# A change to a kernel

A Trainium2 kernel in Tile. Each change is traced through the code before it is run; then its result is given, and at the end why.

## The inputs

From the reference program:

~~~python
D_MODEL = 1024
BATCH = 1
SEQ = 1024
DEPTH = 2
HEAD_DIM = 64
A_Q_HEADS = 8
A_KV_HEADS = 2
A_GROUP = A_Q_HEADS // A_KV_HEADS
WINDOW = 128
BLOCK = 128
B_HEADS = 8
A_WIDTH = A_Q_HEADS * HEAD_DIM
A_KV_WIDTH = A_KV_HEADS * HEAD_DIM
B_WIDTH = B_HEADS * HEAD_DIM
ATTN_WIDTH = A_WIDTH + B_WIDTH
ATTN_SPLITS = (A_WIDTH, A_KV_WIDTH, A_KV_WIDTH, B_WIDTH, B_WIDTH, B_WIDTH, B_HEADS, ATTN_WIDTH)
ATTN_IN = sum(ATTN_SPLITS)
REL_BUCKETS = 32
REL_MAX_EXACT = 16
REL_MAX_DIST = 128
LRU_WIDTH = D_MODEL
LRU_BLOCKS = 8
LRU_BLOCK_W = LRU_WIDTH // LRU_BLOCKS
CONV_WIDTH = 4
LRU_C = 8.0
N_ATTN_LAYERS = (DEPTH + 1) // 2
N_LRU_LAYERS = DEPTH // 2
EPS = 1e-6
kernel_name = "hybrid_swa_fox_rglru_adaln"
_drawn_inputs = setup_inputs
def setup_inputs(seed: int = 0) -> dict:
    key = jax.random.key(seed)
    ks = jax.random.split(key, 22)
    nrm = lambda k, shape, s: jax.random.normal(k, shape, jnp.float32) * s
    a0 = jax.random.uniform(ks[19], (N_LRU_LAYERS, LRU_WIDTH), jnp.float32, 0.9, 0.999) ** (1.0 / LRU_C)
    return {
        "x": nrm(ks[0], (BATCH, SEQ, D_MODEL), 1.0),
        "c": nrm(ks[1], (BATCH, D_MODEL), 1.0),
        "rel_bias": nrm(ks[2], (REL_BUCKETS, A_Q_HEADS), 0.2),
        "norm_g": 1.0 + nrm(ks[3], (DEPTH, D_MODEL), 0.05),
        "ada_w": nrm(ks[4], (DEPTH, D_MODEL, 3 * D_MODEL), 0.3 * D_MODEL ** -0.5),
        "ada_b": nrm(ks[5], (DEPTH, 3 * D_MODEL), 0.02),
        "attn_w_in": nrm(ks[6], (N_ATTN_LAYERS, D_MODEL, ATTN_IN), D_MODEL ** -0.5),
        "attn_sinks": nrm(ks[7], (N_ATTN_LAYERS, A_Q_HEADS), 0.5),
        "attn_b_f": jax.random.uniform(ks[8], (N_ATTN_LAYERS, B_HEADS), jnp.float32, 1.0, 4.0),
        "attn_w_out": nrm(ks[9], (N_ATTN_LAYERS, ATTN_WIDTH, D_MODEL), ATTN_WIDTH ** -0.5),
        "lru_w_in": nrm(ks[10], (N_LRU_LAYERS, D_MODEL, 2 * LRU_WIDTH), D_MODEL ** -0.5),
        "lru_conv_w": nrm(ks[11], (N_LRU_LAYERS, CONV_WIDTH, LRU_WIDTH), CONV_WIDTH ** -0.5),
        "lru_conv_b": nrm(ks[12], (N_LRU_LAYERS, LRU_WIDTH), 0.02),
        "lru_w_a": nrm(ks[13], (N_LRU_LAYERS, LRU_BLOCKS, LRU_BLOCK_W, LRU_BLOCK_W), LRU_BLOCK_W ** -0.5),
        "lru_b_a": nrm(ks[14], (N_LRU_LAYERS, LRU_WIDTH), 0.02),
        "lru_w_x": nrm(ks[15], (N_LRU_LAYERS, LRU_BLOCKS, LRU_BLOCK_W, LRU_BLOCK_W), LRU_BLOCK_W ** -0.5),
        "lru_b_x": nrm(ks[16], (N_LRU_LAYERS, LRU_WIDTH), 0.02),
        "lru_lambda": jnp.log(a0) - jnp.log1p(-a0),
        "lru_w_out": nrm(ks[17], (N_LRU_LAYERS, LRU_WIDTH, D_MODEL), LRU_WIDTH ** -0.5),
        "final_g": 1.0 + nrm(ks[18], (D_MODEL,), 0.05),
    }
def setup_inputs(seed=0):
    import zlib
    import numpy as np
    out = dict(_drawn_inputs(seed))
    spreads = {}
    factors = {'rel_bias': 8.0,
     'norm_g': 7.075,
     'ada_b': 2.854,
     'attn_sinks': 200.0,
     'attn_b_f': 3.761,
     'lru_conv_b': 4.899,
     'lru_b_a': 42.905,
     'lru_b_x': 36.412}
    for name, (base, spread) in spreads.items():
        noise = np.random.default_rng([zlib.crc32(name.encode()), seed]).standard_normal(out[name].shape)
        drawn = base * np.exp(spread * noise) if base else spread * noise
        out[name] = __import__('jax').numpy.asarray(drawn.astype(out[name].dtype))
    for name, factor in factors.items():
        out[name] = (out[name] * factor).astype(out[name].dtype)
    return out
~~~

## The kernel

This version passes the check below. Parts that the changes do not touch are left out, as marked.

~~~python
import collections
import math
from contextlib import ExitStack, contextmanager, nullcontext
import numpy as np
import concourse.bass as bass
import concourse.tile as tile
from concourse import mybir
from concourse.masks import make_identity
from concourse._compat import with_exitstack
F32 = mybir.dt.float32
F32R = mybir.dt.float32r
AF = mybir.ActivationFunctionType
ALU = mybir.AluOpType
PSUM = bass.MemoryType.PSUM
WARM = 6
EARLY = 12
NS = 5
FIRST = 18
AHEAD = 4
RUN = 32
P = 128
S = 1024
D = 1024
KT = D // P
HALF = 512
NB = S // P
BIG = 3.0e38
EPS = 1e-6
C_C, C_G0, C_G1, C_FG = 0, 8, 16, 24
C_AB0, C_AB1 = 32, 56
C_CW, C_CB, C_BA, C_BX, C_LAM = 80, 112, 120, 128, 136
NCOL = 144
T_AK, T_AQ, T_GATE, T_BQ, T_BK, T_BV = 0, 1, 5, 13, 17, 21
def r32(ap):
    return ap.bitcast(F32)
# ... lines 36 to 59 left out
):
# ... lines 61 to 63 left out
        def __init__(self, name, engine):
            self.name, self.engine = name, engine
        def __getattr__(self, op):
            issue = getattr(self.engine, op)
            def traced(*args, **kw):
                ins = issue(*args, **kw)
                if self.name in ordered:
                    tc.keep_in_program_order(ins)
                return ins
            return traced
    @contextmanager
    def paced(name):
        ordered.add(name)
        yield
        ordered.discard(name)
    act, dve, gp = Queue("act", nc.scalar), Queue("dve", nc.vector), Queue("gp", nc.gpsimd)
    pe, sync = Queue("pe", nc.tensor), Queue("sync", nc.sync)
    ALL = {"act", "dve", "gp", "pe", "sync"}
    def copy(out, in_, scale=1.0):
        act.activation(out, in_, AF.Copy, scale=scale)
    def mul(eng, out, a, b):
        eng.tensor_tensor(out=out, in0=a, in1=b, op=ALU.mult)
    def add(eng, out, a, b):
        eng.tensor_tensor(out=out, in0=a, in1=b, op=ALU.add)
    def sub(eng, out, a, b):
        eng.tensor_tensor(out=out, in0=a, in1=b, op=ALU.subtract)
# ... lines 90 to 92 left out
    const = ctx.enter_context(tc.tile_pool(name="const", bufs=1))
    wp = ctx.enter_context(tc.tile_pool(name="wp", bufs=1))
    hl = ctx.enter_context(tc.tile_pool(name="hl", bufs=1))
    dram = ctx.enter_context(tc.tile_pool(name="dram", bufs=1, space=bass.MemoryType.DRAM))
    psA = ctx.enter_context(tc.tile_pool(name="psA", bufs=2, space=PSUM))
    psB = ctx.enter_context(tc.tile_pool(name="psB", bufs=2, space=PSUM))
    start = ctx.enter_context(ExitStack())
    psX = [start.enter_context(tc.tile_pool(name="psX", bufs=1, space=PSUM))]
    def ps_mm(name):
        return psA.tile([P, 512], F32, tag="mm", name=name)
    def ps_s(name):
        return psB.tile([P, 512], F32, tag="s", name=name)
    def ps_t(name):
        return psX[0].tile([P, 512], F32, tag="t", name=name)
    def hl_tile(slot, name, dt=F32R):
        return hl.tile([P, KT, HALF], dt, tag=f"hl{slot}", name=name)
    def ps_o(name):
        return psA.tile([P, 512], F32, tag="o", name=name)
    ident = const.tile([P, P], F32, name="ident")
    make_identity(nc, ident)
    ones = const.tile([P, P], F32, name="ones")
    gp.memset(ones, 1.0)
    tiny = const.tile([P, 1], F32, name="tiny")
    gp.memset(tiny, 1e-30)
    tiny2 = const.tile([P, 1], F32, name="tiny2")
    col = const.tile([P, NCOL], F32, name="col")
    sync.dma_start(col, cols)
    nsink = const.tile([P, 8], F32, name="nsink")
    bfb = const.tile([P, 8], F32, name="bfb")
    def log1p_exp_neg_abs(out, z, pool, shape, tag):
        n = [0]
        def t():
            n[0] += 1
            return pool.tile(shape, F32, tag=f"{tag}{n[0]}", name=f"{tag}{n[0]}", bufs=1)
# ... lines 127 to 136 left out
    cact = const.tile([P, KT], F32, name="cact")
    ce = const.tile([P, KT], F32, name="ce")
# ... lines 139 to 145 left out
    gyp = l0.enter_context(tc.tile_pool(name="gyp", bufs=2, reuse_waits="tile"))
    l0a = ctx.enter_context(ExitStack())
    at = l0a.enter_context(tc.tile_pool(name="at", bufs=2, reuse_waits="tile"))
    NP = 4
    BUFS = {"P": NP, "Q": 4, "KH": 3, "KL": 4, "yr": 1}
    def t4(tag, name, dt=F32, bufs=None):
        bufs = bufs or BUFS[tag]
        return at.tile([P, 1024], dt, tag=tag, name=name, bufs=bufs)
    xh = []
    for h in range(2):
        t = gyp.tile([P, KT, HALF], F32, tag="gy", name=f"x_{h}")
        xh.append(t)
    mm = pe.matmul
    def tp(out, in_):
        pe.transpose(out, in_, ident)
    mod = const.tile([P, 2, 24], F32, name="mod")
    gsc = const.tile([P, 2, KT], F32, name="gsc")
    crow = const.tile([P, S], F32, name="crow")
    def mod_dot(t, row, lay, j, initial):
        dve.tensor_tensor_reduce(
            out=t, in0=t, in1=row, op0=ALU.mult, op1=ALU.add, scale=1.0, scalar=initial,
            accum_out=mod[:, lay, j : j + 1],
        )
    def mod_first(c, part):
        j = 8 * part + c
        mod_dot(parts[c][part], crow_ps, 0, j, col[:, C_AB0 + j : C_AB0 + j + 1])
        if part:
            g = col[:, C_G0 + c : C_G0 + c + 1]
            act.activation(gsc[:, 0, c : c + 1], mod[:, 0, j : j + 1], AF.Identity, bias=g, scale=g)
    def scale_of(lay, k0, k1):
        g0 = C_G0 + 8 * lay
        dve.scalar_tensor_tensor(
            out=gsc[:, lay, k0:k1], in0=mod[:, lay, 8 + k0 : 8 + k1], scalar=1.0, in1=col[:, g0 + k0 : g0 + k1],
            op0=ALU.add, op1=ALU.mult,
        )
    def norm_sums(sq, w, name, ps=None):
        psq, steps = sum_steps(sq, w, name, ps)
        for f in steps:
            f()
        return psq
    def sum_steps(sq, w, name, ps=None):
        psq = (ps or ps_t)(f"psq_{name}")
        sq = sq if isinstance(sq, list) else [sq]
        def step(n, i):
            mm(
                psq[:, 2 * i : 2 * i + 2], sq[n][:, i * P : (i + 1) * P], ones[:, 0:2],
                start=(n == 0 and i == 0), stop=(n + 1 == len(sq) and i + 1 == w // P),
            )
        return psq, [lambda n=n, i=i: step(n, i) for n in range(len(sq)) for i in range(w // P)]
    def rstd_of(psq, w, pool, tags, name, ps=None):
        nt = w // P
        v, t = (psq[:, i * P : i * P + 2 * nt] for i in (1, 2))
        y = pool.tile([P, 8], F32, tag="ny", name=f"ny_{name}", bufs=2)[:, : 2 * nt]
# ... lines 199 to 204 left out
        vb = pool.tile([P, nt, P], F32, tag=tags[0], name=f"vb_{name}", bufs=2)
        dve.tensor_copy(vb, v.rearrange("p (i two) -> p i two", two=2)[:, :, 0:1].to_broadcast([P, nt, P]))
        def spread():
            prs = (ps or ps_t)(f"rs_{name}")
            for i in range(nt):
                tp(prs[:, i * P : (i + 1) * P], vb[:, i])
            if ps:
                return prs
            rs = pool.tile([P, w], F32, tag=tags[1], name=f"rsb_{name}", bufs=2)
            copy(rs, prs[:, :w])
            return rs, prs
        return spread
    def modulate_in(h, k, prs):
        x, b = xh[h][:, k], mod[:, 0, k : k + 1]
        dve.scalar_tensor_tensor(out=x, in0=prs, scalar=gsc[:, 0, k : k + 1], in1=x, op0=ALU.mult, op1=ALU.mult)
        act.activation(hh[h][:, k], x, AF.Identity, bias=b)
        act.activation(x, x, AF.Identity, bias=b)
        sub(gp, hlo[h][:, k], x, r32(hh[h][:, k]))
    def split(raw, hi, lo, eng=gp):
        copy(hi, raw)
        sub(eng, lo, raw, r32(hi))
    def load_w(src, shape, name):
        raw = wp.tile(shape, F32, tag="raw", name=f"raw_{name}", bufs=3)
        sync.dma_start(raw, src)
        return raw
    def split_w(src, shape, name):
        return split_raw(load_w(src, shape, name), shape, name)
    def split_raw(raw, shape, name):
        hi = wp.tile(shape, F32R, tag="whi", name=f"whi_{name}", bufs=4)
        lo = wp.tile(shape, F32R, tag="wlo", name=f"wlo_{name}", bufs=4)
        split(raw, hi, lo)
        return hi, lo
    def load_tile(src, name):
        parts = [split_w(src[:, 4 * i : 4 * i + 4], [P, 4, P], f"{name}_{i}") for i in range(2)]
        return [(parts[k // 4][0][:, k % 4], parts[k // 4][1][:, k % 4]) for k in range(KT)]
    def load_raw(src, name):
        return [(load_w(src[:, 4 * i : 4 * i + 4], [P, 4, P], f"{name}_{i}"), f"{name}_{i}") for i in range(2)]
    def half_of(raw):
        hi, lo = split_raw(raw[0], [P, 4, P], raw[1])
        return [(hi[:, k], lo[:, k]) for k in range(4)]
    pending = collections.deque()
    def gemm(ps, w, xhi, xlo, ks=range(KT), first=True, last=True):
        for k in ks:
            whi, wlo = w[k]
            for i, (a, b) in enumerate(((whi, xhi), (wlo, xhi), (whi, xlo))):
                mm(ps, a, b[:, k], start=(first and k == ks[0] and i == 0), stop=(last and k == ks[-1] and i == 2))
                if pending:
                    pending.popleft()()
    def gemm4(ps, w, xhi, xlo, ks=range(KT), last=True, low_x=False):
        steps = []
        for g in range(0, len(ks), 4):
            three = [[(w[k][0], xhi[:, k]), (w[k][1], xhi[:, k]), (w[k][0], xlo[:, k])] for k in ks[g : g + 4]]
            i, j = (1, 2) if low_x else (2, 1)
            steps += [t[m] for t in three for m in (0, i)] + [t[j] for t in three]
        for n, (a, b) in enumerate(steps):
            mm(ps, a, b, start=(n == 0), stop=(last and n + 1 == len(steps)))
            if pending:
                pending.popleft()()
    hh, hlo = [hl_tile(0, "hh_0")], [hl_tile(1, "hlo_0")]
    def proj(ti, name, use):
        w = load_tile(wt[ti], name)
        for h in range(2):
            ps = ps_mm(f"ps_{name}_{h}")
            gemm(ps, w, hh[h], hlo[h])
            use(h, ps)
    gy = [None, None]
    def use_gate(i, h, ps):
        sg = at.tile([P, HALF], F32, tag="pth", name=f"sg_{i}_{h}")
        act.activation(sg, ps, AF.Sigmoid)
        mul(dve, gy[h][:, i], ps, sg)
    wtags = iter(["KH"] * 3 + ["Q"] * 4 + ["KL"] * 2 + ["yr"])
    def start_tile(name):
        return t4(next(wtags), name, F32R)
# ... lines 278 to 280 left out
    def load_start(k):
        raws[k] = wp.tile([P, 4, P], F32, tag="whi", name=f"raws4_{k}", bufs=4)
        sync.dma_start(raws[k], wg4[:, k])
        if k % 4 == 0:
            rawb[k] = load_w(wg1[:, k : k + 4], [P, 4, P], f"raws1_{k}")
    def split_start(k):
        split(raws[k], *(t[:, k % 2] for t in four[k // 2]))
        if k % 4 == 0:
            split(rawb[k], *(t[:, k : k + 4] for t in one))
    def start_w(i, k):
        return tuple(t[:, k % 2, i] for t in four[k // 2]) if i < 4 else tuple(t[:, k] for t in one)
    def load_x(h):
        for k0, k1 in ((0, 2), (2, 4), (4, 6), (6, 7), (7, 8)):
            sync.dma_start(xh[h][:, k0:k1], xT[:, h, k0:k1])
    hl_ada = {}
    parts = {}
    def load_block(c):
        if c < 4:
            if c % 2 == 0:
                hl_ada[c // 2] = hl.tile([P, 2, 2, S], F32, tag=f"hl{2 + c // 2}", name=f"ada0_{c}")
            parts[c] = [hl_ada[c // 2][:, c % 2, i] for i in range(2)]
        elif c == 6:
            t = at.tile([P, 2, S], F32, tag="V", name=f"ada0_{c}")
# ... lines 304 to 309 left out
    def squares(h):
        x = xh[h]
        t = at.tile([P, 4, HALF], F32, tag="V", name=f"sq_{h}")
        sq = [t[:, i] for i in range(4)]
        sq += [at.tile([P, HALF], F32, tag=t, name=f"sq_{t}_{h}_{i}") for t in ("pth", "ptl") for i in range(2)]
# ... lines 315 to 328 left out
    vb8 = at.tile([P, KT, P], F32, tag="P", name="vb8", bufs=NP)
    gp.tensor_copy(vb8, cact.unsqueeze(2).to_broadcast([P, KT, P]))
    pw = ps_o("warm")
    def warm(n):
        for _ in range(n):
            mm(pw[:, :P], ones, ones, start=True, stop=True)
    warm(EARLY)
    crow_ps = psX[0].tile([P, S], F32, name="crow_ps")
# ... lines 337 to 350 left out
    def gate_w(i):
        return wt[T_GATE + i]
    def gate_raw(i):
        t = t4("P", f"raw_gate_{i}").rearrange("p (k e) -> p k e", k=KT)
        sync.dma_start(t, gate_w(i))
        return [(t[:, 4 * n : 4 * n + 4], f"gate_{i}_{n}") for n in range(2)]
    ws, graw = [[]], {}
    for c in range(KT):
# ... lines 359 to 365 left out
        if c == 3:
            graw[NS] = []
            for n in range(2):
                t = wp.tile([P, 4, P], F32, tag="wlo", name=f"raw_gate_{n}", bufs=4)
# ... lines 370 to 388 left out
    psX[0] = ctx.enter_context(tc.tile_pool(name="psT", bufs=2, space=PSUM))
    sync.dma_start(nsink, sinks.partition_broadcast(P))
    sync.dma_start(bfb, b_f.partition_broadcast(P))
    rbt = at.tile([32, 8], F32, tag="rbt", name="rbt", bufs=1)
    sync.dma_start(rbt, rel_bias)
    gy[0] = gyp.tile([P, KT, HALF], F32, tag="gy", name="gy_0")
    gy[1] = gyp.tile([P, KT, HALF], F32, tag="gy", name="gy_1")
    hh.append(hl_tile(2, "hh_1"))
    hlo.append(hl_tile(3, "hlo_1"))
    def gate_first(i):
        use_gate(i, 0, sps[i])
    ws.append(half_of(graw[NS + 1][0]) + half_of(graw[NS + 1][1]))
    kl7 = [t4("KL", f"ws7_{i}", F32R).rearrange("p (k e) -> p k e", k=KT) for i in range(2)]
    for i, (raw, _) in enumerate(graw[NS + 2]):
# ... lines 403 to 428 left out
    def fetch():
        while blocks and room[len(blocks[0])] < 3 - len(blocks[0]):
            u = blocks.popleft()
            n = len(u)
            room[n] += 1
            t = at.tile([P, 2, S], F32, tag="V", name=f"ada_{u[0]}") if n == 2 else t4("P", f"ada_{u[0]}").unsqueeze(1)
            sync.dma_start(t, ada[:, u[0] : u[0] + n])
            for i, m in enumerate(u):
                chunks[m] = t[:, i], n if i + 1 == n else 0
    def mod_row(t, m):
        lay, c0 = ((0, 16), (1, 0), (1, 8), (1, 16))[m // KT]
        j = c0 + m % KT
        ab = C_AB0 + 24 * lay + j
        mod_dot(t, crow, lay, j, col[:, ab : ab + 1])
    def mod_steps(n):
        for _ in range(n):
            t, n = chunks.pop(ndone[0])
            mod_row(t, ndone[0])
            ndone[0] += 1
            if n:
                room[n] -= 1
            fetch()
    NV = 264
    wvs, fraw = [], []
    def load_v(i):
        if i == 0:
            fraw.append(at.tile([P, KT, 8], F32, tag="sp5", name="wfr", bufs=1))
            sync.dma_start(fraw[0], wv[:, :, 128:136])
        return [load_w(wv[:, 4 * i : 4 * i + 4, c : c + P], [P, 4, P], f"wv_{i}_{c}") for c in (0, 136)]
    def split_v(i, raws):
        whi = at.tile([P, 4, NV], F32R, tag="KH", name=f"wvh_{i}", bufs=3)
        wlo = at.tile([P, 4, NV], F32R, tag="Q", name=f"wvl_{i}", bufs=4)
        split(fraw[0][:, 4 * i : 4 * i + 4], whi[:, :, 128:136], wlo[:, :, 128:136])
        for raw, c in zip(raws, (0, 136)):
            split(raw, whi[:, :, c : c + P], wlo[:, :, c : c + P])
        wvs.append((whi, wlo))
    fetch()
    oht = at.tile([32, 384], F32, tag="ptl", name="oht")
    sync.dma_start(oht, onehot)
    mrow = at.tile([8, 384], F32, tag="ptl", name="mrow")
# ... lines 469 to 475 left out
    rd = dram.tile([8, RUN, 384], F32, name="rd")
# ... lines 477 to 498 left out
    def vtile(name):
        return at.tile([P, NB, 2, P], F32R, tag="V", name=name, bufs=2)
    va, vb0 = vtile("va"), vtile("vb0")
    z = at.tile([P, NB + 1, 8], F32, tag="fz", name="fz", bufs=1)
    lam = col[:, C_LAM : C_LAM + 8]
    gp.tensor_copy(z[:, NB], lam)
    for tb in range(NB):
        h, o = tb // 4, (tb % 4) * P
        ps = (ps_mm, ps_o)[tb % 2](f"ps_v_{tb}")
        for k in range(KT):
            whi, wlo = wvs[k // 4]
            for i, (a, b) in enumerate(((hh[h], whi), (hh[h], wlo), (hlo[h], whi))):
# ... lines 511 to 513 left out
                )
        for v, c0 in ((va, 0), (vb0, 136)):
            src = ps[:, c0 : c0 + P].rearrange("p (h d) -> p h d", h=2)
            copy(v[:, tb, :, 0:64], src)
# ... lines 518 to 521 left out
    lf = at.tile([P, NB + 1, 8], F32, tag="lf", name="lf", bufs=1)
    log1p_exp_neg_abs(lf, z, at, [P, NB + 1, 8], "sp")
    dve.scalar_tensor_tensor(out=lf, in0=z, scalar=0.0, in1=lf, op0=ALU.min, op1=ALU.subtract)
    sp, nsp = (const.tile([P, KT], F32, name=n) for n in ("sp", "nsp"))
    dve.tensor_scalar(out=nsp, in0=lf[:, NB], scalar1=8.0, scalar2=None, op0=ALU.mult)
    dve.tensor_scalar(out=sp, in0=lf[:, NB], scalar1=-8.0, scalar2=None, op0=ALU.mult)
    gd = dram.tile([8, NB, S], F32, name="gd")
# ... lines 529 to 557 left out
    def use_q(q, name):
        def use(h, ps):
            o = slice(h * HALF, (h + 1) * HALF)
            for hd, (a, b) in enumerate(((0, 64), (64, 0))):
                copy(q[hd][a : a + 64, o], ps[a : a + 64], scale=-0.125)
                dve.scalar_tensor_tensor(
                    out=q[hd][b : b + 64, o], in0=ps[a : a + 64], scalar=-0.125,
                    in1=r32(q[hd][a : a + 64, o]), op0=ALU.mult, op1=ALU.subtract,
                )
        return use
    def use_k(kh, kl):
        def use(h, ps):
            o = slice(h * HALF, (h + 1) * HALF)
            for hd, (a, b) in enumerate(((0, 64), (64, 0))):
                copy(kh[hd][a : a + 64, o], ps[a : a + 64])
                lo = kl[hd][a : a + 64, o]
                sub(dve, lo, ps[a : a + 64], r32(kh[hd][a : a + 64, o]))
                if hd:
                    dve.tensor_copy(kh[hd][b : b + 64, o], r32(kh[hd][a : a + 64, o]))
                else:
                    copy(kh[hd][b : b + 64, o], ps[a : a + 64])
                gp.tensor_copy(kl[hd][b : b + 64, o], r32(lo))
        return use
    def qtiles(name):
        return [t4("Q", f"{name}_{i}", F32R) for i in range(2)]
    def scores(ps, q, n, kh, kl, ks):
        nq = slice(n * P, (n + 1) * P)
        mm(ps, q[:, nq], kh[:, ks], start=True, stop=False)
        mm(ps, q[:, nq], kl[:, ks], start=False, stop=True)
    dripping = []
    def split_t(pt, w, name):
        hi = at.tile([P, HALF], F32R, tag="pth", name=f"pth_{name}")
        lo = at.tile([P, HALF], F32R, tag="ptl", name=f"ptl_{name}")
        with paced("act") if dripping else nullcontext():
            copy(hi[:, :w], pt[:, :w])
        sub(dve, lo[:, :w], pt[:, :w], r32(hi[:, :w]))
        return hi, lo
    def gather(o, y, hd, j):
        a, b = ((0, 64), (64, 0))[hd]
        tmp = at.tile([P, 2, P], F32, tag="tmp", name="tmp")
        copy(tmp[a : a + 64], o[b : b + 64])
        add(dve, y[a : a + 64, 2 * j : 2 * j + 2], o[a : a + 64], tmp[a : a + 64])
    def inverse(rs, n0, n, name):
        rs = rs[:, n0 : n0 + n]
        dve.reciprocal(rs, rs)
        rb = []
        for i in range(0, n, 2):
            rb.append(at.tile([P, 2, 2, 64], F32, tag="rb", name=f"rb_{name}_{i}"))
            gp.tensor_copy(rb[-1], rs[:, i : i + 2].unsqueeze(3).to_broadcast([P, 2, 2, 64]))
        return rb
    def spread_rb(pt, rb):
        for r in range(2 * len(rb)):
            tp(pt[:, r * P : (r + 1) * P], rb[r // 2][:, r % 2].rearrange("p a b -> p (a b)"))
    def finish(y, pt, ti, n0, n, eng=gp):
        h, off = n0 // 4, (n0 % 4) * P
        g = gy[h][:, ti, off : off + n * P]
        mul(dve, g, pt, g)
        mul(eng, g, g, y[:, n0 : n0 + n].rearrange("p a b -> p (a b)"))
    def heads_out(name):
        y = t4("yr", f"y_{name}", bufs=1).rearrange("p (n q) -> p n q", n=NB)
        rs = at.tile([P, NB, 2], F32, tag="rs", name=f"rs_{name}")
        return y, rs
    def unit_a(p, j, q, kh, kl, out):
        kv = p // 2
        box = {}
        def score(r):
            y, rs = out()
            if r == 0:
                box["pr"] = t4("P", f"pA_{p}_{j}").rearrange("p (r h k) -> p r h k", r=2, h=2)
                box["sk"] = at.tile([P, 2, 2], F32, tag="sk", name=f"skA_{p}_{j}")
# ... lines 628 to 631 left out
            mn = at.tile([P, 2], F32, tag="mn", name=f"mn{nm}")
            k0 = max(n - 1, 0) * P
            c0 = 0 if n else P
            for hd in range(2):
                scores(ps[:, hd * 256 : (hd + 1) * 256], q()[hd], n, kh[kv], kl[kv], slice(k0, k0 + 256))
            for hd in range(2):
                hx = 2 * p + hd
                sc = ps[:, hd * 256 : (hd + 1) * 256]
                dve.tensor_tensor_reduce(
                    out=pr_[:, r, hd, c0:256], in0=sc[:, 0 : 256 - c0], in1=bias[hx // 4][:, hx % 4, c0:256],
                    op0=ALU.add, op1=ALU.min, scale=1.0, scalar=nsink[:, hx : hx + 1],
                    accum_out=mn[:, hd : hd + 1],
                )
                act.activation(
                    pr_[:, r, hd, c0:256], pr_[:, r, hd, c0:256], AF.Exp, bias=mn[:, hd : hd + 1], scale=-1.0,
                    accum_out=rs[:, n, hd : hd + 1],
                )
            sub(gp, sk[:, r], mn, nsink[:, 2 * p : 2 * p + 2])
            if r:
                act.activation(sk, sk, AF.Exp)
                add(gp, rs[:, 2 * j : 2 * j + 2], rs[:, 2 * j : 2 * j + 2], sk)
        def turn(r):
            n = 2 * j + r
            nm = f"A_{p}_{n}"
            pt = ps_t(f"pt{nm}")
            f0 = 0 if n else 1
            for f in range(f0, 2):
                for hd in range(2):
                    i = (f - f0) * 2 + hd
                    tp(pt[:, i * P : (i + 1) * P], box["pr"][:, r, hd, f * P : (f + 1) * P])
            box[r] = split_t(pt, (2 - f0) * 256, nm)
            if r and j % 2:
                box["rb"] = inverse(out()[1], 2 * j - 2, 4, f"A_{p}_{j}")
        def product(r):
            n = 2 * j + r
            f0 = 0 if n else 1
            if r == 0:
                box["o"] = ps_o(f"oA_{p}_{j}")
            o = box["o"]
            for i, src in enumerate(box[r]):
                for f in range(f0, 2):
                    mm(
                        o[:, r * 256 : (r + 1) * 256], va[:, n - 1 + f, kv],
                        src[:, (f - f0) * 256 : (f - f0 + 1) * 256],
                        start=(f == f0 and i == 0), stop=(f == 1 and i == 1),
                    )
            if r:
                ov = o.rearrange("p (r h q) -> p r h q", r=2, h=2)
                for hd in range(2):
                    gather(ov[:, :, hd], out()[0], hd, j)
        def end():
            pt = ps_t(f"rbT_A_{p}_{j}")
            spread_rb(pt, box["rb"])
            finish(out()[0], pt, p, 2 * j - 2, 4, dve if j == 3 else gp)
        two = range(2)
        return {
            "S": [(0.43, lambda r=r: score(r)) for r in two],
            "T": [(0.43, lambda r=r: turn(r)) for r in two],
            "V": [(0.43, lambda r=r: product(r)) for r in two],
            "E": [(0.43, end)] * (j % 2),
            "P": 1,
        }
    def pieces(n):
        e = (n + 1) * P
        if e <= 512:
            return [(0, max(e, 256), e)]
        a = (e // P + 1) // 2 * P
        return [(0, a, a), (a, e, e)]
    def unit_b(p, hd, j, src, out):
        hx = 2 * p + hd
        prs, box = [], {}
        def score(r, i):
            q, kh, kl, v = src()
            y, rs = out()
            n = 2 * j + r
            e = (n + 1) * P
            nm = f"B_{hx}_{n}"
            if i == 0:
                pr_ = t4("P", f"p{nm}")
                prs.append(pr_)
                sync.dma_start(pr_[:, :e], gd[hx, n, :e].partition_broadcast(P))
                gp.affine_select(
                    out=pr_[:, n * P : e], in_=pr_[:, n * P : e], pattern=[[-1, P]], compare_op=ALU.is_ge,
                    fill=BIG, base=0, channel_multiplier=1,
                )
                box["mn"] = at.tile([P, 2], F32, tag="mn", name=f"mn{nm}")
            pr_, mn = prs[r], box["mn"]
            a, b, bu = pieces(n)[i]
            ps = ps_s(f"s{nm}_{i}")
            scores(ps[:, : b - a], q[hd], n, kh[hd], kl[hd], slice(a, b))
            dve.tensor_tensor_reduce(
                out=pr_[:, a:bu], in0=ps[:, : bu - a], in1=pr_[:, a:bu], op0=ALU.add, op1=ALU.min,
                scale=1.0, scalar=BIG if i == 0 else mn[:, 0:1], accum_out=mn[:, i : i + 1],
            )
            if i == len(pieces(n)) - 1:
                act.activation(
                    pr_[:, :e], pr_[:, :e], AF.Exp, bias=mn[:, i : i + 1], scale=-1.0,
                    accum_out=rs[:, n, hd : hd + 1],
                )
                if hd and r:
                    box["rb"] = inverse(rs, 2 * j, 2, f"B_{p}_{j}")
        def turn(mg):
            nm = f"B_{hx}_{j}_{mg}"
            pt = ps_t(f"pt{nm}")
            where, w = [], 0
            for m in (2 * mg, 2 * mg + 1):
                r0 = 1 if m == 2 * j + 1 else 0
                where.append((m, r0, w))
                for r in range(r0, 2):
                    tp(pt[:, w : w + P], prs[r][:, m * P : (m + 1) * P])
                    w += P
            box[mg] = (where, *split_t(pt, w, nm))
        def product(mg):
            v = src()[3]
            if mg == 0:
                box["o"] = ps_o(f"oB_{hx}_{j}")
                if hd:
                    spread_rb(box["o"][:, 256:512], box["rb"])
            o = box["o"]
            where, hi, lo = box.pop(mg)
            for i, t in enumerate((hi, lo)):
                for m, r0, w0 in where:
                    mm(
                        o[:, r0 * P : 256], v[:, m, hd], t[:, w0 : w0 + (2 - r0) * P],
                        start=(m == 0 and i == 0), stop=(m == 2 * j + 1 and i == 1),
                    )
            if mg == j:
                gather(o[:, 0:256].rearrange("p (r q) -> p r q", r=2), out()[0], hd, j)
                if hd:
                    finish(out()[0], o[:, 256:512], 4 + p, 2 * j, 2, dve if j == 3 else gp)
        return {
            "S": [
                (2 * max(b - a, 128) / 2400, lambda r=r, i=i: score(r, i))
                for r in range(2) for i, (a, b, _) in enumerate(pieces(2 * j + r))
            ],
            "T": [(0.43, lambda m=m: turn(m)) for m in range(j + 1)],
            "V": [(0.43 + 0.22 * (hd and m == 0), lambda m=m: product(m)) for m in range(j + 1)],
            "E": [],
            "P": 2,
        }
    def use_v(v, name):
        def use(h, ps):
            t = at.tile([P, HALF], F32, tag="tv", name=f"vt_{name}_{h}", bufs=1)
            copy(t, ps)
            def later():
                pt = ps_t(f"vT_{name}_{h}")
                for i in range(4):
                    tp(pt[:, i * P : (i + 1) * P], t[:, i * P : (i + 1) * P])
                for hd in range(2):
                    src = pt.rearrange("p (t h d) -> p t h d", t=4, h=2)[:, :, hd]
                    o = v[:, 4 * h : 4 * h + 4, hd]
                    copy(o[:, :, 0:64], src)
                    sub(dve, o[:, :, 64:128], src, r32(o[:, :, 0:64]))
            return later
        return use
    MM = 512 / 2400
    late, drip = [], collections.deque()
    def fill(jobs, ahead=lambda: None):
        jobs = list(jobs)
        ws = {0: jobs[0][0]()}
        for n, (_, ks, xs, use) in enumerate(jobs):
            if n + 1 < len(jobs):
                ws[n + 1] = jobs[n + 1][0]()
            else:
                ahead()
            w = ws.pop(n)
            for h, (xhi, xlo) in xs().items():
                ps = ps_mm(f"ps_fill_{h}")
                cnt = 0
                for k in ks:
                    whi, wlo = w[k]
                    for i, (a, b) in enumerate(((whi, xhi), (wlo, xhi), (whi, xlo))):
                        mm(ps, a, b[:, k], start=(k == ks[0] and i == 0), stop=(k == ks[-1] and i == 2))
                        cnt += 1
                        if late and cnt == 9:
                            late.pop()()
                        if drip and cnt % 8 == 0:
                            with paced("act"):
                                drip.popleft()()
                        yield MM
                x = use(h, ps)
                if x:
                    late.append(x)
    def both():
        return {h: (hh[h], hlo[h]) for h in range(2)}
    def lazy(make):
        got = []
        def get():
            if not got:
                got.append(make())
            return got[0]
        return get
    def job(ti, name, use):
        return (lazy(lambda: load_tile(wt[ti], name)), range(KT), both, use)
    kha = [t4("KH", f"kha_{i}", F32R) for i in range(2)]
    kla = [t4("KL", f"kla_{i}", F32R) for i in range(2)]
    def q_job(ti, name):
        q = lazy(lambda: qtiles(name))
        return q, job(ti, name, lambda h, ps: use_q(q(), name)(h, ps))
    def b_jobs(p):
        q, jq = q_job(T_BQ + p, f"bq_{p}")
        kh = lazy(lambda: [t4("KH", f"khb_{p}_{i}", F32R) for i in range(2)])
        kl = lazy(lambda: [t4("KL", f"klb_{p}_{i}", F32R) for i in range(2)])
        jk = job(T_BK + p, f"bk_{p}", lambda h, ps: use_k(kh(), kl())(h, ps))
        if p == 0:
            return (lambda: (q(), kh(), kl(), vb0)), [jq, jk]
        v = lazy(lambda: vtile(f"vb{p}"))
        jv = job(T_BV + p - 1, f"bv_{p}", lambda h, ps: use_v(v(), f"bv_{p}")(h, ps))
        return (lambda: (q(), kh(), kl(), v())), [jq, jv, jk]
    units, starts, jobs = [], [], []
    for p in range(4):
        q, jq = q_job(T_AQ + p, f"aq_{p}")
        jobs.append([jq] if p else [job(T_AK, "ak", use_k(kha, kla)), jq])
        starts.append(len(units))
        out = lazy(lambda p=p: heads_out(f"A_{p}"))
        units += [unit_a(p, j, q, kha, kla, out) for j in range(4)]
    for p in range(4):
        src, js = b_jobs(p)
        jobs.append(js)
        starts.append(len(units))
        out = lazy(lambda p=p: heads_out(f"B_{p}"))
        units += [unit_b(p, hd, j, src, out) for hd in range(2) for j in range(4)]
    GAP_T, GAP_V, GAP_P = 1, 2, 1
    slots, first_slot = [], {}
    si = ti_ = 0
    sdone, tdone = {}, {}
    s_left, t_left = list(units[0]["S"]), None
    due = collections.defaultdict(list)
    k = 0
    while ti_ < len(units) or any(x >= k for x in due):
        slot = list(due.pop(k, []))
        if ti_ < len(units) and ti_ in sdone and k > sdone[ti_] + GAP_T:
            u = units[ti_]
            if t_left is None:
                t_left = list(zip(u["T"], u["V"]))
            t, v = t_left.pop(0)
            slot.append(t)
            due[k + GAP_V].append(v)
            if not t_left:
                tdone[ti_] = k
                for e in u["E"]:
                    due[k + GAP_V + 1].append(e)
                t_left = None
                ti_ += 1
        if si < len(units):
            held = sum(u["P"] for n, u in enumerate(units[: si + 1]) if n not in tdone or tdone[n] + GAP_P >= k)
            if held <= NP:
                first_slot.setdefault(si, k)
                slot.append(s_left.pop(0))
                if not s_left:
                    sdone[si] = k
                    si += 1
                    s_left = list(units[si]["S"]) if si < len(units) else []
        slots.append(slot)
        k += 1
    def weave(slots, gen, total, first=0):
        cost = [sum(c for c, _ in s) for s in slots]
        left = total - sum(next(gen) for _ in range(first))
        for i, slot in enumerate(slots):
            rest = sorted(cost[i:])
            level, acc = 0.0, 0.0
            for n, c in enumerate(rest):
                level = (left + acc + c) / (n + 1)
                acc += c
                if n + 1 == len(rest) or level <= rest[n + 1]:
                    break
            give = max(level - cost[i], 0.0)
            left -= give
            part = give / max(len(slot), 1)
            for _, f in slot:
                f()
                budget[0] += part
                while budget[0] > 0 and gen is not None:
                    c = next(gen, None)
                    if c is None:
                        gen = None
                        break
                    budget[0] -= c
        if gen is not None:
            for _ in gen:
                pass
    budget = [0.0]
    ordered.add("pe")
    def total(js):
        return sum(len(ks) * 3 * len(list(xs())) * MM for _, ks, xs, _ in js)
    for n, _ in enumerate(fill(jobs[0], jobs[1][0][0])):
        if n == 48:
            decay()
        elif n == 60:
            scale_of(1, 0, KT)
    LEAD = 2
    cuts = [0] + [first_slot[s] - LEAD for s in starts[1:]]
    yh, yl = [], []
    class Parts:
        def __init__(self, tiles):
            self.tiles = [t.rearrange("p (k s) -> p k s", k=2) for t in tiles]
        def __getitem__(self, i):
            return self.tiles[i[1] // 2][:, i[1] % 2]
    def split_act(ti, h):
        if h == len(yh):
            yh.append(hl_tile(3 * h, f"yh_{h}"))
            if h:
                tags = ("Q", "Q", "KH", "KL")
                yl.append(Parts([t4(t, f"yl_1_{i}", F32R) for i, t in enumerate(tags)]))
            else:
                yl.append(hl_tile(1, "yl_0"))
        copy(yh[h][:, ti], gy[h][:, ti])
        sub(dve if ti % 2 and h else gp, yl[h][:, ti], gy[h][:, ti], r32(yh[h][:, ti]))
    def then_split(jq, jv, jk):
        weights, ks, xs, use = jk
        def use_and_split(h, ps):
            use(h, ps)
            if h == 0:
                drip.extend(lambda ti=ti: split_act(ti, 0) for ti in range(KT - 2))
        def part(h):
            return (*jv[:2], lambda: {h: (hh[h], hlo[h])}, jv[3])
        return [jq, part(0), (weights, ks, xs, use_and_split), part(1)]
    def residual(xn, ps, lay, e):
        dve.scalar_tensor_tensor(
            out=xn, in0=ps, scalar=mod[:, lay, 16 + e : 17 + e], in1=xn, op0=ALU.mult, op1=ALU.add
        )
    x1, w7, wo = [], [], []
    def use_o0(e):
        def use(h, ps):
            residual(x1[0][:, e], ps, 0, e)
            with paced("act"):
                if e:
                    split_act(e - 1, 1)
            if e == 4:
                w7.append(at.tile([P, 2, KT, P], F32R, tag="V", name="w7"))
                for i in range(2):
                    es = slice(4 * i, 4 * i + 4)
                    raw = at.tile([P, 4, P], F32, tag="tv", name=f"w7raw_{i}", bufs=1)
                    sync.dma_start(raw, wo0.rearrange("e p k c -> p e k c")[:, es, KT - 1])
                    split(raw, w7[0][:, 0, es], w7[0][:, 1, es])
        return use
    def o0_job(e):
        def weights():
            with paced("act"):
                return load_tile(wo0[e], f"o0a_{e}")
        return (lazy(weights), range(KT - 1), lambda: {0: (yh[0], yl[0])}, use_o0(e))
    o0 = [o0_job(e) for e in range(KT)]
    jobs.append(o0)
    jobs[7] = then_split(*jobs[7])
    for i in range(7):
        dripping[:] = [1] * (i == 6)
        weave(slots[cuts[i] : cuts[i + 1]], fill(jobs[i + 1], jobs[i + 2][0][0]), total(jobs[i + 1]), 0 if i else FIRST)
    dripping.clear()
    def square_sum(sqa, xn, e, pool, name, tag="sq"):
        if e == 0:
            act.activation(sqa, xn, AF.Square)
        else:
            sq = pool.tile([P, xn.shape[-1]], F32, tag=tag, name=f"sq_{name}_{e}", bufs=2)
            act.activation(sq, xn, AF.Square)
            add(dve, sqa, sqa, sq)
    x1.append(hl_tile(2, "x1_0", F32))
    for e in range(KT):
        sync.dma_start(x1[0][:, e], xT[:, 0, e])
    split_act(KT - 2, 0)
    def load_o0c(e):
        if e < KT:
            wo.append(load_tile(wo0[e], f"o0c_{e}"))
    weave(slots[cuts[7] :], fill(o0, lambda: load_o0c(0)), total(o0))
    split_act(KT - 1, 0)
    x1d = dram.tile([P, 2, KT, HALF], F32, name="x1d")
    x1.append(Parts([t4("P", f"x1_1_{i}") for i in range(4)]))
    h1h, h1l = [], []
    sqt = [t4("KH", f"sqs_{i}").rearrange("p (h s) -> p h s", h=2) for i in range(2)]
    sqa, sq7 = ([t[:, h] for h in range(2)] for t in sqt)
    def end_o0(h, e, ps):
        x = x1[h][:, e]
        residual(x, ps, 0, e)
        sync.dma_start(x1d[:, h, e], x)
        if h == 0 or e + 1 < KT:
            square_sum(sqa[h], x, e, at, f"o0_{h}", "pth")
        else:
            act.activation(sq7[h], x, AF.Square)
    class Chain:
        def __init__(self, h, slots):
            self.h, self.slots = h, slots
        def sums(self):
            h = self.h
            self.psq, steps = sum_steps([sqa[h], sq7[h]][: 1 + h], HALF, f"n1_{h}")
            pending.extend(steps)
            pending.append(self.root)
        def root(self):
            self.back = rstd_of(self.psq, HALF, at, ("ptl", "pth"), f"n1_{self.h}", ps_t)
        def spread(self):
            self.prs = self.back()
            self.hi, self.lo = (hl_tile(self.slots[i], f"h1{'hl'[i]}_{self.h}") for i in range(2))
            h1h.append(self.hi)
            h1l.append(self.lo)
        def pair(self, k0):
            for k in (k0, k0 + 1):
                x, hi, lo = (t[:, k] for t in (x1[self.h], self.hi, self.lo))
                b = mod[:, 1, k : k + 1]
                y = ps_s(f"xs_{self.h}_{k}") if k == k0 else x
                dve.scalar_tensor_tensor(
                    out=y, in0=self.prs, scalar=gsc[:, 1, k : k + 1], in1=x, op0=ALU.mult, op1=ALU.mult
                )
                act.activation(hi, y, AF.Identity, bias=b)
                if k == k0:
                    dve.scalar_tensor_tensor(out=lo, in0=y, scalar=b, in1=r32(hi), op0=ALU.add, op1=ALU.subtract)
                else:
                    act.activation(x, x, AF.Identity, bias=b)
                    sub(gp, lo, x, r32(hi))
        def end(self):
            self.spread()
            for k in range(0, KT, 2):
                self.pair(k)
    chains = [Chain(0, (0, 1)), Chain(1, (2, 3))]
    turn = [0]
    def ps_1(name):
        turn[0] += 1
        return (ps_mm, ps_o)[turn[0] % 2](name)
    def products_of(ps, w, xhi, xlo, parts):
        for k in range(KT):
            gemm(ps, w, xhi, xlo, [k], first=(k == 0), last=(k == KT - 1))
            if k in parts:
                parts[k]()
    def o0b(e):
        ps = (ps_s, ps_t)[e % 2](f"ps_o0b_{e}")
        gemm(ps, {KT - 1: (w7[0][:, 0, e], w7[0][:, 1, e])}, yh[0], yl[0], range(KT - 1, KT))
        end_o0(0, e, ps)
    def both_o0b():
        o0b(KT - 2)
        split_act(KT - 1, 1)
        o0b(KT - 1)
    for e in range(KT):
# ... lines 1061 to 1063 left out
        if e == 0:
            parts = {k: lambda k=k: o0b(k) for k in range(KT - 2)}
            parts[KT - 2] = both_o0b
        elif e == 1:
            parts = {5: chains[0].sums}
        elif e == 2:
            parts = {3: chains[0].spread, 5: lambda: chains[0].pair(0)}
        elif e == 3:
            parts = {k: lambda k=k: chains[0].pair(k) for k in (2, 4, 6)}
        ps = ps_1(f"ps_o0c_{e}")
        products_of(ps, wo[e], yh[1], yl[1], parts)
# ... lines 1075 to 1077 left out
    def proj1(ti, name, h, w, ps=None, parts={}):
        ps = ps or ps_1(f"ps_{name}_{h}")
        if parts:
            products_of(ps, w, h1h[h], h1l[h], parts)
        else:
            gemm4(ps, w, h1h[h], h1l[h], low_x=(name in ("lx_0", "lx_1")))
        return ps
# ... lines 1085 to 1091 left out
    y1p = ctx.enter_context(tc.tile_pool(name="y1p", bufs=1, reuse_waits="tile"))
    rp = l1.enter_context(tc.tile_pool(name="rp", bufs=1, reuse_waits="tile"))
    y1h = y1p.tile([P, KT, S], F32R, name="y1h")
    y1l = y1p.tile([P, KT, S], F32R, name="y1l")
# ... lines 1096 to 1101 left out
    def load_next():
        if halves:
            src, i, name = halves.popleft()
            raws.append((load_w(src[:, 4 * i : 4 * i + 4], [P, 4, P], f"{name}_{i}"), f"{name}_{i}"))
    def split_next():
        w = []
        for _ in range(2):
            w += half_of(raws.popleft())
            load_next()
        ready.append(w)
    wout, wr, w0, wrs_out = [], [], [], []
    def split_out(e, engs=(gp, gp), parts=(0, 1)):
        n = e - 1
        if n % 4 == 0 and 0 in parts:
            wr[:] = [hl.tile([P, 4, KT, P], F32R, tag=f"hl{n // 4 * 2 + i}", name=f"wo1_{e}_{i}") for i in range(2)]
            wrs_out.append(list(wr))
        for c in parts:
            split(raws.popleft()[0], *(t[:, n % 4, 4 * c : 4 * c + 4] for t in wr), engs[c])
            load_next()
        if 1 in parts:
            wout.append([(wr[0][:, n % 4, k], wr[1][:, n % 4, k]) for k in range(KT)])
    late_rows = {}
    def load_row(c):
        if c < KT:
            late_rows[c] = rt("mod", c, bufs=2)
            sync.dma_start(late_rows[c], ada[:, 24 + c])
    def mod_late(c):
        mod_row(late_rows.pop(c), 24 + c)
    def rt(tag, c, dt=F32, w=S, bufs=1):
        return rp.tile([P, w], dt, tag=tag, name=f"{tag}_r{c}", bufs=bufs)
    def half(h):
        return slice(h * HALF, (h + 1) * HALF)
    def at_c(c0, c):
        return col[:, c0 + c : c0 + c + 1]
# ... lines 1136 to 1143 left out
        def taps():
            for j in range(3):
                d = 3 - j
                parts = [(xc[:, o + d : o + HALF], ps[:, 0 : HALF - d])] + [(xc[:, o : o + d], xts[c][:, 3 - d : 3])] * h
                for out, src in parts:
                    dve.scalar_tensor_tensor(
                        out=out, in0=src, scalar=at_c(C_CW + 8 * j, c), in1=out, op0=ALU.mult, op1=ALU.add
                    )
        return taps
    def split_xc(c, hs=slice(0, S)):
        if c not in split_x:
            split_x[c] = rt("xch", c, F32R), rt("xcl", c, F32R)
        hi, lo = split_x[c]
        copy(hi[:, hs], xcs[c][:, hs])
        sub(dve, lo[:, hs], xcs[c][:, hs], r32(hi[:, hs]))
    def load_r(c):
        wrs[c] = {}
        for src, t in ((wa, "r"), (wx, "i")):
            raw = rt("wr", c, w=P, bufs=2)
            sync.dma_start(raw, src[:, c])
            wrs[c][t] = raw, rt("wrh", c, F32R, w=P, bufs=2), rt("wrl", c, F32R, w=P, bufs=2)
    def split_r(c):
        for raw, hi, lo in wrs[c].values():
            copy(hi, raw)
            sub(gp, lo, raw, r32(hi))
    def gates(c):
        out = {}
        for t, ps_ in (("r", ps_s), ("i", ps_t)):
            _, whi, wlo = wrs[c][t]
            xch, xcl = split_x[c]
            out[t] = [ps_(f"ps{t}_{c}_{h}") for h in range(2)]
            for h, ps in enumerate(out[t]):
                for i, (a, b) in enumerate(((whi, xch), (wlo, xch), (whi, xcl))):
                    mm(ps, a, b[:, half(h)], start=(i == 0), stop=(i == 2))
        return out
    def gate_s(c, h):
        sg = sgs[c, h] = rp.tile([P, HALF], F32, tag="sg", name=f"sg_r{c}_{h}", bufs=4)
        act.activation(sg, lgs[c, h], AF.Sigmoid)
        mul(dve, sg, lgs[c, h], sg)
    def gate_a(c, h, eng=gp):
        mul(eng, sgs[c, h], sgs[c, h], hss[c][:, half(h)])
    def gate_b(c, h, eng=gp):
        sg = sgs.pop((c, h))
        copy(y1h[:, c, half(h)], sg)
        sub(eng, y1l[:, c, half(h)], sg, r32(y1h[:, c, half(h)]))
# ... lines 1189 to 1204 left out
    def sig_ri(c, ps):
        r, i_ = rt("r", c), rt("i", c)
        for o, t, cb in ((r, "r", C_BA), (i_, "i", C_BX)):
            for h in range(2):
                act.activation(o[:, half(h)], ps[t][h], AF.Sigmoid, bias=at_c(cb, c))
        return r, i_
# ... lines 1211 to 1321 left out
    xp = ctx.enter_context(tc.tile_pool(name="xp1", bufs=2, reuse_waits="tile"))
    norms = []
    def end_norm(xn, psq, t0, tw):
        for e in range(KT):
            act.activation(xn[:, e], xn[:, e], AF.Copy, scale=col[:, C_FG + e : C_FG + e + 1])
        rs, prs = rstd_of(psq, tw, xp, ("vb", "rsb"), f"n2_{t0}")()
        for e in range(KT):
            mul(*((gp, xn[:, e], xn[:, e], rs) if e % 4 == 3 else (dve, xn[:, e], xn[:, e], prs[:, :tw])))
            if e % 2:
                sync.dma_start(outT[:, e - 1 : e + 1, t0 : t0 + tw], xn[:, e - 1 : e + 1])
    def gate_rows():
        ps = ps_s("gate_rows")[0:KT, 0:P]
        tp(ps, mod[:, 1, 16:24])
        rows = xp.tile([KT, P], F32, tag="grows", name="grows", bufs=1)
        copy(rows, ps)
        dgate = dram.tile([KT, P], F32, name="dgate")
        sync.dma_start(dgate[0 : KT - 1], rows[1:KT])
        sync.dma_start(dgate[KT - 1 : KT], rows[0:1])
        sync.dma_start(grow, dgate.rearrange("e p -> (e p)").partition_broadcast(P))
    def x1_steps():
        def step(b, g, i, box=[]):
            if i == 0:
                box[:] = [(ps_s, ps_t)[g](f"x1t_{b}_{g}")]
            tp(box[0][:, i * P : (i + 1) * P], xl[:, (4 * g + i + 1) % KT, b * P : (b + 1) * P])
            if i == 3:
                copy(x1t[:, b, 512 * g : 512 * g + 512], box[0])
        return [lambda b=b, g=g, i=i: step(b, g, i) for b in range(2) for g in range(2) for i in range(4)]
    for t0, tw in ((0, 512), (512, 256)):
        h, o = t0 // HALF, t0 % HALF
        ts = slice(t0, t0 + tw)
        xn = xp.tile([P, KT, tw], F32, tag=f"xn{tw}", name=f"x2_{t0}", bufs=1)
        sqa = xp.tile([P, tw], F32, tag="sqa", name=f"sqa2_{t0}")
        for e in range(KT):
            sync.dma_start(xn[:, e], x1d[:, h, e, o : o + tw])
        if t0:
            grow, gfrow = (xp.tile([P, S], F32, tag=n, name=n, bufs=1) for n in ("grow", "gfrow"))
            sync.dma_start(gfrow, fgrow.partition_broadcast(P))
            pending.append(gate_rows)
            xl = xp.tile([P, KT, 256], F32, tag="xl", name="x2_768", bufs=1)
            sync.dma_start(xl, x1d[:, 1, :, 256:512])
            x1t = xp.tile([P, 2, S], F32, tag="x1t", name="x1t", bufs=1)
# ... lines 1363 to 1397 left out
    for b in range(2):
        tok = slice(768 + b * P, 768 + (b + 1) * P)
        u, xo = xl.rearrange("p (b e) t -> p b (e t)", b=2)[:, b], x1t[:, b]
        ss = xp.tile([P, 8], F32, tag="ss", name=f"ss_{b}")
        parts = ((0, 512), (512, 512)) if b == 0 else ((0, 512), (512, 256), (768, 256))
        for i, (o, w) in enumerate(parts):
# ... lines 1404 to 1418 left out
            sq = xp.tile([P, 512], F32, tag="sq", name=f"sqt_{b}_{i}", bufs=2)
# ... lines 1420 to 1443 left out
def _buckets(n):
    n = np.arange(n, dtype=np.int32)
    nf = np.maximum(n, 1).astype(np.float32)
    large = 16 + (np.log(nf / np.float32(16)) / np.float32(math.log(128 / 16)) * np.float32(16)).astype(np.int32)
    return np.where(n < 16, n, np.minimum(large, 31))
def layouts(inputs):
    f = {k: np.asarray(v) for k, v in inputs.items()}
    def kt(w):
        return w.reshape(KT, P, -1).transpose(1, 0, 2)
    def tiles(w):
        k = kt(w)
        return k.reshape(P, KT, -1, P).transpose(2, 0, 1, 3)
    def colv(v):
        return v.reshape(-1, P).T
# ... lines 1458 to 1491 left out
def kernel(**inputs):
# ... lines 1493 to 1496 left out
    args = [
        nc.dram_tensor(f"in_{n}_dram", a.shape, mybir.dt.from_np(a.dtype), kind="ExternalInput").ap()
        for n, a in arrays.items()
    ]
    out = nc.dram_tensor("out_0_dram", (S * D,), F32, kind="ExternalOutput").ap()
# ... lines 1502 to 1510 left out
~~~

## The check

Each version is built for the chip and then run in the instruction-level simulator with its race detector on. The run must end, and the outputs must be finite and agree with the reference within bounds. A version can fail by a data race, a semaphore race, a deadlock, NaN or inf, wrong values, a read of memory that it has not written, or a refusal by the build. The simulator fills memory that was never written with NaN and refuses most reads of bytes that still belong to an earlier tile. Tile gives a tile its slot at its first write; tiles of one tag take their slots in the order in which the code first writes them, while other ready work may be reordered; a deadlock over slots is found when the kernel is built. The race detector takes semaphore waits and drains, with what follows from them, as order. Queue order serves between TensorE's matmuls and transposes, except in the row-tile case below; on another engine it does not order a compute instruction's write after an earlier compute instruction's read, whatever the distance. It also counts as data races, when nothing orders them, two engines on one PSUM bank and 32-partition quadrant, reads included; two matmuls from different row tiles of one tiling mode into one bank and quadrant; and two Pool instructions in which different Q7 cores both read or both write the same 16 partitions, the cores being counted from each operand's start partition. A wait on an engine's compute instruction covers its earlier compute instructions. Most reads of SBUF or PSUM bytes last written under another tensor's name are refused, padding included.

## Change 1, to the kernel above

~~~diff
--- before.py
+++ after.py
@@ -837,7 +837,7 @@
             return (lambda: (q(), kh(), kl(), vb0)), [jq, jk]
         v = lazy(lambda: vtile(f"vb{p}"))
         jv = job(T_BV + p - 1, f"bv_{p}", lambda h, ps: use_v(v(), f"bv_{p}")(h, ps))
-        return (lambda: (q(), kh(), kl(), v())), [jq, jv, jk]
+        return (lambda: (q(), kh(), kl(), v())), [jq, jv, jk] if p == 3 else [jk, jq, jv]
     units, starts, jobs = [], [], []
     for p in range(4):
         q, jq = q_job(T_AQ + p, f"aq_{p}")
~~~

### Trace

1. The diff has one hunk, the return of `b_jobs(p)`.
   - For p = 3 the list stays `[jq, jv, jk]`, and p = 0 returns earlier with `[jq, jk]`. For p = 1 and 2 it becomes `[jk, jq, jv]`.
   - The conditional binds only to the list, so the tuple's first element is unchanged.
   - Touched: the first-write order of tags "KH" (3 slots), "KL" (4), "Q" (4), "V" (2) and "tv" (1), PSUM tag "mm" (2 slots), and the weight prefetch `jobs[i + 2][0][0]`.

2. Prefetch. `ahead` is now the K job's `lazy` loader. `fill` calls the same memoised function again as `jobs[0][0]()`, so the weights are loaded once. `jobs[7] = then_split(*jobs[7])` unpacks the p = 3 list, whose order is kept. This closes.

3. V moved last. `use_v` returns `later`, which is popped at `if late and cnt == 9`. For h = 0 it pops inside h = 1 of the same job. For h = 1 it now stays in `late` until matmul 9 of the next fill. Could a product read rows 4 to 7 of `v` first? The next weave starts `LEAD` = 2 slots before the next p's first score. Row m = 4 is first read by a j = 2 product, several slots later, so the write precedes it in program order. "tv" has one slot, and `later` runs before the next `use_v`. This closes.

4. KL and Q. Each p takes two tiles of four slots, so the pair for p reuses the pair of p-2 (or the A tiles), whose readers come before. "V" has two slots, and `vb1` replaces `va`. These do not need the currently active pair to end.

5. KH has three slots. For p = 1 the live tiles at the weave over units B p = 0 are `khb_0_0` and `khb_0_1`; `kha_1` is finished with the last A scores. `use_k` for h = 0 writes `kh[0]` first, so `khb_1_0` takes the third slot. At hd = 1 it writes `copy(kh[hd][a : a + 64, o], ps[a : a + 64])`, the first write of `khb_1_1`. Which slot can that be? Only one released by `khb_0_0`, read by every hd = 0 score of p = 0, or by `khb_0_1`, read still later by the hd = 1 scores.

6. Slot table by hand, from the `while` loop. A units take two S slots each, so unit 15 scores at k = 30, 31 and turns at 33, 34.
   - Unit 16 (B p = 0, hd 0, j 0) scores at 32, 33 and turns at 35.
   - Unit 17 is held back by `held <= NP` until 36 and scores at 36, 37.
   - Unit 18 has four pieces, at 38 to 41.
   - Unit 19 (j = 3) scores at 42 to 45.
   - Unit 20 (hd 1) starts at 47, and unit 24 (p = 1) at 63.

   So `cuts[4]` = 30 and `cuts[5]` = 61, and the last read of `khb_0_0` is issued in slot 45.

7. Where does the fill stand there? `jobs[5]` has 3 × 48 = 144 matmuls of 0.213, total 30.7. The 31 slots cost about 26.8 together, giving a level near 1.86. The costs of slots 30 to 41 sum to about 11.4, so about 22.3 - 11.4 = 10.9 is given by the end of slot 41. That is about 51 matmuls. By the end of slot 45 it is about 14.6, or 68 matmuls. Matmul 49, the first of `jq` for h = 0, is therefore written around slot 41, ahead of unit 19's scores in slots 42 to 45. The margin to slot 45 is about 20 matmuls, so rounding does not reverse it.

8. Does that matmul wait for the K evacuation? `ps_mm` uses tag "mm" in `psA` with `bufs=2`. K h = 0 and K h = 1 take the two slots. `jq` h = 0 needs the slot of K h = 0 (or of h = 1). The first is released only after its hd = 1 copy into `khb_1_1`. The second is no help: its `use_k` also writes `khb_1_1`.

9. Can PE pass over the waiting matmul? `ordered.add("pe")` precedes the weaves, and `Queue` then calls `tc.keep_in_program_order(ins)` for each PE instruction. Unit 19's `scores` cannot be moved ahead. The cycle is: `jq` matmul → "mm" release → copy into `khb_1_1` → release of `khb_0_0` → unit 19 scores → behind the `jq` matmul on PE.

10. Was it open before? With K last, K h = 0 ends at matmul 120, after slot 45. The hd = 0 readers are then already written, so `khb_0_0` can be released. The old order avoids this cycle. The same reversed pattern recurs for p = 2.

11. Omitted lines in `unit_a` and `score` do not decide this. No race or wrong value comes earlier, because the slot cycle concerns scheduling at build. The forecast is a deadlock over the KH and "mm" slots, found while the kernel is built.

Verdict before the run: it deadlocks (chance of passing: 4 in 100).

### Result

The version deadlocked.

~~~text
DeadlockException: Deadlock detected!
Tile x1_0_5078 (needed by I-5079, InstDMACopy from kernel.py::69) is waiting for a slot of tag 'hl2' of pool 'hl' (bufs=1); all of that tag's slots are held by hh_1_513.
Tile khb_1_1_2959 (needed by I-2966, InstActivation from kernel.py::69) is waiting for a slot of tag 'KH' of pool 'at' (bufs=3); all of that tag's slots are held by khb_0_0_2626, khb_0_1_2627, khb_1_0_2958.
Tile pB_1_0_3219 (needed by I-3220, InstDMACopy from kernel.py::69) is waiting for a slot of tag 'P' of pool 'at' (bufs=4); all of that tag's slots are held by pB_0_4_3001, pB_0_5_3049, pB_0_6_3107, pB_0_7_3150.
Tile ps_fill_0_3088 (needed by I-3089, InstMatmult from kernel.py::69) is waiting for a slot of tag 'mm' of pool 'psA' (bufs=2); all of that tag's slots are held by ps_fill_0_2757, ps_fill_1_2970.
Tile whi_bk_2_0_3307 (needed by I-3309, InstActivation from kernel.py::69) is waiting for a slot of tag 'whi' of pool 'wp' (bufs=4); all of that tag's slots are held by whi_bq_1_0_2747, whi_bq_1_1_2753, whi_bv_1_0_3078, whi_bv_1_1_3084.
Tile raw_bq_2_1_3555 (needed by I-3556, InstDMACopy from kernel.py::69) is waiting for a slot of tag 'raw' of pool 'wp' (bufs=3); all of that tag's slots are held by raw_bk_2_0_3305, raw_bk_2_1_3311, raw_bq_2_0_3549.
If the tiles on a line above must be live at the same time, raise bufs= for their tag or give some of them another tag.
  line 1502, in kernel: with tile.TileContext(nc, schedule_with_timeline_sim=True) as tc:
~~~

## Trying a fix

Steps 5 to 9 found it. The "KH" line has khb_1_1_2959 waiting on khb_0_0_2626, khb_0_1_2627, khb_1_0_2958; the "mm" line has ps_fill_0_3088 waiting on ps_fill_0_2757 and ps_fill_1_2970. A repair must take K out of first place; V can stay last.

~~~diff
--- before.py
+++ after.py
@@ -838,5 +838,5 @@
         v = lazy(lambda: vtile(f"vb{p}"))
         jv = job(T_BV + p - 1, f"bv_{p}", lambda h, ps: use_v(v(), f"bv_{p}")(h, ps))
-        return (lambda: (q(), kh(), kl(), v())), [jq, jv, jk] if p == 3 else [jk, jq, jv]
+        return (lambda: (q(), kh(), kl(), v())), [jq, jv, jk] if p == 3 else [jq, jk, jv]
     units, starts, jobs = [], [], []
     for p in range(4):
~~~

K h = 0 now ends at matmul 72, and its "mm" slot is next wanted at matmul 97, by V h = 0. The last hd = 0 scores come near matmul 68 for p = 1 and, by a rough count, near 74 for p = 2, so they precede that wait on PE. No slot is added. The p = 2 margin is the thinner one, about 23 matmuls. The delayed `later` of V remains the other risk, but its rows are first read slots afterwards. Chance of passing: 87 in 100.

The patched version passed the check.

The run confirms the order `[jq, jk, jv]` at build and in the simulator; it measured neither margin, and the patched version was not run on a chip. The patch cures the fault and adds no ordering. It gives up K's first place, keeping V last and K ahead of V. "A repair must take K out of first place" is too strong: a fourth "KH" slot could also break the cycle, if SBUF has room.

## Why change 1 failed

The rule comes from the code: `ordered.add("pe")` makes `tc.keep_in_program_order(ins)` hold every TensorE instruction of the weaves in program order, so a matmul that waits for a slot holds up all later ones. In the kernel before the change, K came last in the fills for p = 1 and p = 2. No matmul of the same fill then wanted back a slot whose evacuation waited for the hd = 0 scores.

On a chip. The build stops while the instructions are being ordered, so no program exists and nothing reaches a chip.

The trace in hindsight. The forecast was right, and steps 5 to 9 decided it. The recount agrees with steps 6 and 7: about 51 matmuls by the end of slot 41 and 68 by slot 45. The ids agree too, since `ps_fill_0_3088` falls between `pB_0_5_3049` and `pB_0_6_3107`. Step 10's recurrence for p = 2 was not seen by itself, because the build stopped at p = 1; the patched version reorders p = 2 as well and passed. That pass also bears out the closures of steps 3 and 4 with V last, for the order it uses.

To carry over. When jobs woven between attention units are reordered and TensorE is kept in program order, count the matmul that first needs back the PSUM slot of the job taking the short tag. Check that the last readers of the tile it replaces are issued before that matmul.
